# A change to a kernel

A Trainium2 kernel in Tile for eight cores. Each change is traced through the code before it is run; then its result is given, and at the end why.

## The inputs

From the reference program:

~~~python
D_MODEL = 1024
BATCH = 1
SEQ = 1024
DEPTH = 1
N_META = 16
BLOCK_Q = 128
META_PAD = BLOCK_Q - N_META
ATTN_HEADS = 8
HEAD_DIM = 64
ATTN_WIDTH = ATTN_HEADS * HEAD_DIM
CONV_GROUPS = 8
CONV_WIDTH = 512
CONV_K = 3
D_FF = 2816
NORM_EPS = 1e-6
IN_SPLITS = (ATTN_WIDTH, ATTN_WIDTH, ATTN_WIDTH, ATTN_HEADS,
             CONV_WIDTH, CONV_WIDTH, CONV_WIDTH, D_MODEL, D_MODEL)
IN_COLS = ATTN_WIDTH * 3 + ATTN_HEADS + CONV_WIDTH * 3 + D_MODEL * 2
kernel_name = "hybrid_fox_shortconv_macaron_layer"
_drawn_inputs = setup_float32
def setup_float32(seed: int = 0) -> dict:
    key = jax.random.key(0)
    ks = jax.random.split(key, 24)
    nrm = lambda k, shape, scale: jax.random.normal(k, shape, jnp.float32) * scale
    gain = lambda k: 1.0 + 0.05 * jax.random.normal(k, (DEPTH, D_MODEL), jnp.float32)
    return {
        "x": nrm(ks[0], (BATCH, SEQ, D_MODEL), 1.0),
        "meta_tokens": nrm(ks[1], (N_META, D_MODEL), 1.0),
        "w_in": nrm(ks[2], (DEPTH, D_MODEL, IN_COLS), D_MODEL ** -0.5),
        "b_forget": nrm(ks[3], (DEPTH, ATTN_HEADS), 0.1),
        "conv_w": nrm(ks[4], (DEPTH, CONV_K, CONV_WIDTH), CONV_K ** -0.5),
        "w_attn_branch": nrm(ks[5], (DEPTH, ATTN_WIDTH, D_MODEL), ATTN_WIDTH ** -0.5),
        "w_conv_branch": nrm(ks[6], (DEPTH, CONV_WIDTH, D_MODEL), CONV_WIDTH ** -0.5),
        "w_out": nrm(ks[7], (DEPTH, D_MODEL, D_MODEL), D_MODEL ** -0.5),
        "g_ffn1_pre": gain(ks[8]),
        "g_ffn1_post": gain(ks[9]),
        "w_ffn1_in": nrm(ks[10], (DEPTH, D_MODEL, 2 * D_FF), D_MODEL ** -0.5),
        "w_ffn1_out": nrm(ks[11], (DEPTH, D_FF, D_MODEL), D_FF ** -0.5),
        "g_mix_pre": gain(ks[12]),
        "g_mix_post": gain(ks[13]),
        "g_ffn2_pre": gain(ks[14]),
        "g_ffn2_post": gain(ks[15]),
        "w_ffn2_in": nrm(ks[16], (DEPTH, D_MODEL, 2 * D_FF), D_MODEL ** -0.5),
        "w_ffn2_out": nrm(ks[17], (DEPTH, D_FF, D_MODEL), D_FF ** -0.5),
    }
def setup_float32(seed=0):
    import zlib
    import numpy as np
    out = dict(_drawn_inputs(seed))
    spreads = {}
    factors = {'b_forget': 2.966, 'g_ffn2_post': 3.631}
    for name, (base, spread) in spreads.items():
        noise = np.random.default_rng([zlib.crc32(name.encode()), seed]).standard_normal(out[name].shape)
        drawn = base * np.exp(spread * noise) if base else spread * noise
        out[name] = __import__('jax').numpy.asarray(drawn.astype(out[name].dtype))
    for name, factor in factors.items():
        out[name] = (out[name] * factor).astype(out[name].dtype)
    return out
def setup_inputs():
    return {k: jnp.asarray(v).astype(jnp.bfloat16) for k, v in setup_float32(0).items()}
~~~

## The kernel

This version passes the check below. Parts that the changes do not touch are left out, as marked.

~~~python
import numpy as np
import ml_dtypes
import concourse.bass as bass
from concourse import mybir
from concourse.libnrt import PhysicalAddress, get_dma_mask_from_physical, logical_to_physical_core_id
FP = mybir.dt.float32
BF = mybir.dt.bfloat16
I32 = mybir.dt.int32
ACT = mybir.ActivationFunctionType
OP = mybir.AluOpType
AX = mybir.AxisListType
ET = mybir.EngineType
EPS = 1e-6
D = 1024
FH = 1408
NF = 11
T = 272
CHUNKS = ((0, 2), (2, 5), (5, 8), (8, 11))
def input_shard_spec():
    return {}
def _core_table():
    tab = np.zeros((8, 7, 8), np.float32)
# ... lines 23 to 35 left out
def _masks():
    out = np.zeros((4, 128, 4, 128), np.float32)
    q = np.arange(128)
    for m in range(4):
        for j in range(4):
            if j == m:
                out[m, :, j, :] = np.where(q[None, :] <= q[:, None], 0.0, 1e30)
            elif j > m:
                out[m, :, j, :] = 1e30
    return out.reshape(4, 128, 512).astype(ml_dtypes.bfloat16)
def kernel(tc, ins, outs):
    nc = tc.nc
    out_d = outs[0]
    pe, act, dve, pool, sp = nc.tensor, nc.scalar, nc.vector, nc.gpsimd, nc.sync
# ... lines 50 to 52 left out
    ):
        def st(shape, dt, name, tag=None, bufs=1):
            return sb.tile(shape, dt, name=name, tag=tag or name, bufs=bufs)
        def pmm(name, shape=(128, 512), dt=FP):
            return ps.tile(list(shape), dt, name=name, tag="b", bufs=7)
        def pT(name, shape=(128, 512), dt=FP):
            return ps.tile(list(shape), dt, name=name, tag="t", bufs=1)
# ... lines 60 to 67 left out
        xt = [st([128, D], BF, "xa"), st([128, D], BF, "xb"), st([16, D], BF, "xm", "mx2")]
        sp.dma_start(out=xt[0][:], in_=x_d[bass.ds(g * 128, 128), :])
        sp.dma_start(out=xt[2][:], in_=ins["meta_tokens"][:, :])
        ident = st([128, 128], BF, "ident")
        act.dma_start(out=ident[:], in_=ident_d[:, :])
        vecs1 = st([8, 128], BF, "vecs1")
        act.dma_start(out=vecs1[:], in_=ins["g_ffn1_pre"][0].rearrange("(k p) -> k p", p=128))
        act.preload_act_table(ACT.Silu)
        sp.dma_start(out=xt[1][:], in_=x_d[bass.ds(896 - g * 128, 128), :])
        pend, W = {}, {}
        last = [None]
        def mm(*args, **kw):
            last[0] = pe.matmul(*args, **kw)
        def piece(key, shape, tag, src, part=None):
            def go():
                if key not in W:
                    W[key] = st(shape, BF, "_".join(str(i) for i in key) if isinstance(key, tuple) else key, tag)
                t = W[key][:] if part is None else W[key][:, part]
                ins_ = sp.dma_start(out=t, in_=src)
                if last[0] is not None:
                    tc.add_manual_dep(ins_.ins, last[0].ins.name,
                                      mybir.DependencyInfo(mybir.DependencyClass.Sync, mybir.DependencyReason.DATA))
            pend.setdefault(key, []).append(go)
        def load(*keys):
            for k in keys:
                for go in pend.pop(k):
                    go()
        for n, name in ((1, "w_ffn1_in"), (2, "w_ffn2_in")):
            w = ins[name][0].rearrange("(k p) c -> p k c", p=128)
            for c, (lo, hi) in enumerate(CHUNKS):
                for ab in range(2):
                    piece((f"w{n}in", c, ab), [128, 8, 128 * (hi - lo)], f"win{c}{ab}",
                          w[:, :, bass.ds(f * FH + ab * 2816 + lo * 128, 128 * (hi - lo))])
        KCH = {1: CHUNKS, 2: [(i, min(i + 2, NF)) for i in range(0, NF, 2)]}
        KTAG = {1: [f"wout{c}" for c in range(4)], 2: ["wk", "wv", "wq", "wcc", "wci", "wcb"]}
# ... lines 103 to 106 left out
        def wout(n, k):
            c = [i for i, (lo, hi) in enumerate(KCH[n]) if lo <= k < hi][0]
            return W[f"w{n}out", c][:, k - KCH[n][c][0], :]
        WM = ((0, 4), (4, 8), (8, 11))
        for i, (lo, hi) in enumerate(WM):
            piece(("wm", i), [128, hi - lo, 256], ("tg0", "tg1", "mx0")[i],
                  ins["w_ffn1_out"][0][bass.ds(f * FH + lo * 128, 128 * (hi - lo)), bass.ds(g * 256, 256)].rearrange("(k p) c -> p k c", p=128))
        for ph, name, tag in (("f1", "g_ffn1_post", "gb"), ("mx", "g_mix_post", "xa"), ("f2", "g_ffn2_post", "xb")):
# ... lines 115 to 123 left out
        for name, key, tag in (("wba", "w_attn_branch", "wout0"), ("wbc", "w_conv_branch", "wout1")):
            for i, row in ((0, f * 256), (1, 256 - f * 256)):
                piece(name, [128, 4, 512], tag,
                      ins[key][0][bass.ds(row, 256), bass.ds(f * 512, 512)].rearrange("(k p) c -> p k c", p=128), slice(2 * i, 2 * i + 2))
        for i in range(2):
            piece(("wo", i), [128, 2, D], f"wout{2 + i}",
                  ins["w_out"][0][bass.ds(f * 512 + 256 * i, 256), :].rearrange("(k p) c -> p k c", p=128))
        for c in range(4):
            load(("w1in", c, 0), ("w1in", c, 1))
        load(*[("wm", i) for i in range(3)])
        load(*[("w1out", i) for i in range(4)])
        load(("gpost", "f1"))
        vecs = st([22, 128], BF, "vecs")
        for i, n in enumerate(("g_mix_pre", "g_ffn2_pre")):
            sp.dma_start(out=vecs[8 * i:8 * i + 8, :], in_=ins[n][0].rearrange("(k p) -> k p", p=128))
        for j in range(3):
            sp.dma_start(out=vecs[16 + 2 * j:18 + 2 * j, :],
                         in_=ins["conv_w"][0, j, bass.ds(f * 256, 256)].rearrange("(k p) -> k p", p=128))
        load("wf")
        bfb = st([128, 4], BF, "bfb")
        sp.dma_start(out=bfb[:], in_=ins["b_forget"][0:1, bass.ds(f * 4, 4)].to_broadcast([128, 4]))
        tab = st([128, 56], FP, "tab")
        sp.dma_start(out=tab[:], in_=tab_d[bass.ds(pid, 1), :].to_broadcast([128, 56]))
        tri = st([128, 128], FP, "tri")
        sp.dma_start(out=tri[:], in_=tri_d[:, :])
        onesf = st([128, 128], FP, "onesf")
        pool.memset(onesf[:], 1.0)
        warm = st([128, 512], BF, "warm", "hid1")
        dve.memset(warm[:], 0.0)
        h = [st([128, D], FP, "h0"), st([128, D], FP, "h1")]
        OFF, NT = (0, 144, 128), (128, 128, 16)
        CS = (slice(0, 144), slice(144, 272))
        CM = (slice(0, 128), slice(128, 272))
        LO = (0, 16)
        xn = st([128, 8, T], BF, "xn")
        KT = st([67, 8, 4, 128], BF, "KT")
        KM = st([67, 4, 16], BF, "KM")
        VT = st([128, 8, 256], BF, "VT")
        VM = st([16, 256], BF, "VM")
        bsall = [st([128, 8, 4], FP, f"bsall{s}") for s in range(2)]
# ... lines 164 to 175 left out
        ):
            sems = iter(cc.sems)
            def pair_send(dst, src):
                sem = next(sems)
                for arm in tc.SwitchCoreId([ET.Pool], n=128):
                    ph = arm.pa.phys
                    to = PhysicalAddress.from_phys(ph ^ 1)
                    cc.remote_dma(dst, src, remote_sem=sem, pid=to.pnc, routing_id=to.rid,
                                  dma_engine_mask=get_dma_mask_from_physical(ph, ph ^ 1))
                cc.wait_inc(sem, 16, acquire=[dst])
            def bcast(dst, src):
                sem = next(sems)
                inc = cc.remote_dma_broadcast_einops(dst, src, remote_sem=sem, repeat="R p f -> S p R f")
                cc.wait_inc(sem, inc, acquire=[dst])
            def mates(arm):
                r = arm.logical % 8
                base = arm.logical - r
                return r, [logical_to_physical_core_id(base + i, arm.node_id_4, trn_type="TRN2") for i in range(8)]
            def quad_masks(ph, targets):
                taken, res = 0, [0] * len(targets)
                for i in sorted(range(len(targets)), key=lambda i: bin(get_dma_mask_from_physical(ph, targets[i])).count("1")):
                    free = get_dma_mask_from_physical(ph, targets[i]) & ~taken
                    mine = [e for e in range(16) if free >> e & 1][:4]
                    assert len(mine) == 4
                    res[i] = sum(1 << e for e in mine)
                    taken |= res[i]
                return res
            def quad_send(parts, acquire):
                sem = next(sems)
                for arm in tc.SwitchCoreId([ET.Pool], n=512):
                    r, phys = mates(arm)
                    targets = [phys[2 * i + r % 2] for i in range(4)]
                    trs = []
                    for tp, mask in zip(targets, quad_masks(arm.pa.phys, targets)):
                        to = PhysicalAddress.from_phys(tp)
                        pcs = [([s], [bass.Dst(d, rid=to.rid, pnc=to.pnc, write_sem=sem.sem)]) for d, s in parts(r // 2)]
                        trs.append(bass.RemoteDMATransfer(dma_engine_mask=mask, pieces=pcs))
                    cc.remote_dma_fused(trs)
                cc.wait_inc(sem, 16, acquire=acquire)
            waiting = []
            def spawn(delay, gen):
                item = [delay, gen]
                waiting.append(item)
                return item
            def tick():
                for item in list(waiting):
                    if item[0] > 0:
                        item[0] -= 1
                    elif next(item[1], "end") == "end":
                        waiting.remove(item)
            def finish(*items):
                for item in items:
                    if item in waiting:
                        waiting.remove(item)
                        for _ in item[1]:
                            pass
            def bc(v, n):
                return v.unsqueeze(2).to_broadcast([128, v.shape[1], n])
            def kappa(mul):
                return 2 / (0.703952253 ** 3 * mul)
            def rstd(ss, n, mul, name, eng=pool):
                v, a, r = (st([128, 1], FP, f"{i}{name}", f"nw{i}", 3)[0:n, :] for i in "var")
                eng.tensor_scalar(v, ss[0:n, 0:1], EPS * kappa(mul) ** 2, ss[0:n, 1:2], OP.add, OP.add)
                eng.tensor_scalar(r.bitcast(I32), v.bitcast(I32), -0.5, float(0x5F1FFFF9), OP.mult, OP.add)
                eng.tensor_scalar(a, r, r, v, OP.mult, OP.mult)
                eng.tensor_scalar(r, a, -2.38924456, r, OP.add, OP.mult)
                eng.tensor_scalar(a, r, r, v, OP.mult, OP.mult)
                eng.tensor_scalar(r, a, -3 / 0.703952253 ** 2, r, OP.add, OP.mult)
                return r
            HALF = (slice(0, 512), slice(512, 1024))
            def sums(name):
                return st([128, 2], FP, f"ss{name}", "ss", 6)
            def sumsq(ss, src, n, c, mul, name):
                jk = st([128, 512], BF, f"jk{name}{c}", "jk", 2)
                act.activation(jk[0:n, :], src, ACT.Square, scale=kappa(mul) / 32.0, accum_out=ss[0:n, c:c + 1])
            def to_feat(xs, n, s, c, gain, tp):
                k = slice(4 * c, 4 * c + 4)
                for kk in range(4 * c, 4 * c + 4):
                    pe.transpose(tp[:, kk - 4 * c, 0:n], xs[0:n, kk * 128:(kk + 1) * 128], ident[0:n, 0:n])
                dve.tensor_tensor(xn[:, k, OFF[s]:OFF[s] + n], tp[:, :, 0:n], bc(gain[:, k], n), OP.mult)
            def feat_tiles(name):
                return [pmm(f"tp{name}{c}", (128, 4, 128), BF) for c in range(2)]
            def pre_norm(src, s, ss, gain, name):
                n = NT[s]
                r = rstd(ss, n, 1.0, name)
# ... lines 261 to 276 left out
            gv1 = st([128, 8], FP, "gv1")
            ssx = {s: sums(f"x{s}") for s in (0, 2, 1)}
            xs0 = {s: st([128, D], BF, f"xsx{s}", ("xs", "xs", "P")[s], 2) for s in (0, 2, 1)}
            r0 = {}
            for s in (0, 2, 1):
                pool.memset(ssx[s][:, 1:2], 0.0)
            jkx = st([128, D], BF, "jkx", "mx1")
            act.activation(jkx[:], xt[0][:], ACT.Square, scale=kappa(1.0) / 32.0, accum_out=ssx[0][:, 0:1])
            jkm = st([16, D], BF, "jkm", "PT", 2)
            dve.scalar_tensor_tensor(jkm[:], xt[2][:], kappa(1.0) ** 2 / D, xt[2][:], OP.mult, OP.mult, accum_out=ssx[2][0:16, 0:1])
            act.activation(jkx[:], xt[1][:], ACT.Square, scale=kappa(1.0) / 32.0, accum_out=ssx[1][:, 0:1])
            r0[0] = rstd(ssx[0], 128, 1.0, "x0", dve)
            r0[2] = rstd(ssx[2], 16, 1.0, "x2", pool)
            r0[1] = rstd(ssx[1], 128, 1.0, "x1", pool)
            for c in range(2):
                dve.tensor_scalar(xs0[0][:, HALF[c]], xt[0][:, HALF[c]], r0[0], None, OP.mult)
            dve.tensor_copy(gv1[:], gps[:, 0:8])
            act.mul(xs0[2][0:16, :], xt[2][:], r0[2])
            act.mul(xs0[1][:], xt[1][:], r0[1])
            def in_feat(s):
                tp = feat_tiles(f"x{s}")
                for c in range(2):
                    to_feat(xs0[s], NT[s], s, c, gv1, tp[c])
# ... lines 300 to 302 left out
            def ffn_in(ph, n_, m, s):
                c = [i for i, (lo, hi) in enumerate(CHUNKS) if lo <= m < hi][0]
                o = (m - CHUNKS[c][0]) * 128
                cs = CS[s] if ph == "f1" else slice(OFF[s], OFF[s] + 128)
                n = cs.stop - cs.start
                if m == 0:
                    hid[s] = st([128, NF, n], BF, f"hid{ph}{s}", f"hid{s}")
                pab = pmm(f"ab{ph}{m}{s}")
                for ab in range(2):
                    for k in range(8):
                        mm(pab[:, 256 * ab:256 * ab + n], W[f"w{n_}in", c, ab][:, k, o:o + 128], xn[:, k, cs], start=k == 0, stop=k == 7)
                sil = st([128, 144], BF, f"sil{ph}{m}{s}", "sil", 2)
                act.activation(sil[:, 0:n], pab[:, 0:n], ACT.Silu)
                dve.tensor_tensor(hid[s][:, m, :], sil[:, 0:n], pab[:, 256:256 + n], OP.mult)
            own = {}
            def proj_out(ph, s, c, nk, x, w, scale, tick=None):
                po = pmm(f"po{ph}{s}{c}")
                for k in range(nk):
# ... lines 321 to 324 left out
                if c:
                    dve.tensor_scalar(o[:], po[:], scale, None, OP.mult)
                else:
                    act.mul(o[:], po[:], scale)
                pair_send(rv[ph, s, c][:], o)
                own[s, c] = o
            def ffn_out(ph, n_, s, c, tick=None):
                proj_out(ph, s, c, NF, lambda k: hid[s][:, k, 0:128], lambda k: wout(n_, k), 1.0, tick)
            def post(ph, s, n, src, dst, mul, add, nxt):
                y = st([128, D], BF, f"y{ph}{s}", "P", 2)
                ss = sums(f"{ph}{s}")
                for c in range(2):
                    add(y, c)
                if s == 2:
                    yield
                for c in range(2):
                    sumsq(ss, y[0:n, HALF[c]], n, c, mul, f"{ph}{s}")
                yg = st([128, D], BF, f"yg{ph}{s}", "xs", 2)
                (pool if s == 2 else dve).tensor_tensor(yg[0:n, :], y[0:n, :], W["gpost", ph][0:n, :], OP.mult)
                yield
                r = rstd(ss, n, mul, f"{ph}{s}")
                yield
                if s == 2:
                    pool.tensor_scalar(yg[0:n, :], yg[0:n, :], r, None, OP.mult)
                    pool.tensor_tensor(dst[0:n, :], yg[0:n, :], src[0:n, :], OP.add)
                    yield
                    yield
                else:
                    for c in range(2):
                        dve.scalar_tensor_tensor(dst[:, HALF[c]], yg[0:n, HALF[c]], r, src[:, HALF[c]], OP.mult, OP.add)
                    yield
                if nxt is not None:
                    for c in range(2):
                        sumsq(nxt, dst[:, HALF[c]], n, c, 1.0, f"{ph}{s}n")
                    yield
            def pair_add(ph, s):
                def add(y, c):
                    dve.tensor_tensor(y[:, HALF[c]], own[s, c][:], rv[ph, s, c][:], OP.add)
                return add
            def chain_to(ph, s, src, dst, mul, gain):
                ss = sums(f"{ph}{s}n")
                yield from post(ph, s, 128, src, dst, mul, pair_add(ph, s), ss)
                yield from pre_norm(dst, s, ss, gain, f"{ph}{s}n")
            def meta_chain(gain):
                v = rvm[:].rearrange("p (g f) c -> p f g c", f=2)
                def add(y, c):
                    gs = slice(2 * c, 2 * c + 2)
                    pool.tensor_tensor(y[0:16, HALF[c]].rearrange("p (g c) -> p g c", g=2), v[:, 0, gs], v[:, 1, gs], OP.add)
                hm = st([16, D], BF, "hm", "mx1")
                ss = sums("mn")
                yield from post("f1", 2, 16, xt[2], hm, 0.5, add, ss)
                yield from pre_norm(hm, 2, ss, gain, "mn")
            ffn_in("f1", 1, 0, 0)
            in_feat(1)
            ffn_in("f1", 1, 1, 0)
            for m in range(2):
                ffn_in("f1", 1, m, 1)
            for m in range(2, 5):
                ffn_in("f1", 1, m, 0)
            for m in range(2, 5):
                ffn_in("f1", 1, m, 1)
            for m in range(5, 11):
                ffn_in("f1", 1, m, 0)
            for m in range(5, 7):
                ffn_in("f1", 1, m, 1)
            pm = pmm("pm")
            for k in range(NF):
# ... lines 392 to 395 left out
            for c in range(2):
                ffn_out("f1", 1, 0, c)
            gps2 = pmm("gps2", (128, 1024), BF)
            pe.transpose(gps2[:, 0:22], vecs[:], ident[0:22, 0:22])
            gv = st([128, 22], FP, "gv")
            act.copy(gv[:], gps2[:, 0:22])
            gmx, gf2, cw = gv[:, 0:8], gv[:, 8:16], gv[:, 16:22]
            cm = spawn(1, meta_chain(gmx))
            ca = spawn(3, chain_to("f1", 0, xt[0], h[0], 0.5, gmx))
            load("wk")
            for m in range(7, 11):
                ffn_in("f1", 1, m, 1)
                load(*(("wv", "wq"), ("wcc",), ("wci",), ("wcb", "wga"))[m - 7])
                tick()
            load("wgc")
            for c in range(2):
                ffn_out("f1", 1, 1, c, tick)
                tick()
            finish(ca)
            cb = spawn(4, chain_to("f1", 1, xt[1], h[1], 0.5, gmx))
            Ks = [st([67, 4, 128], BF, f"Ks{s}") for s in range(2)]
            Vs = [st([128, 256], BF, f"Vs{s}") for s in range(2)]
            Qt = [st([67, 4, 128], BF, f"Qt{s}") for s in range(2)]
            for s in range(2):
                pool.memset(Qt[s][64:67, :, :], -1.0)
            msum = st([128, 4], FP, "msum")
            tg = [st([128, 2, 4, 128], BF, f"tg{i}") for i in range(2)]
            ue = [st([128, 2, 130], BF, f"ue{i}") for i in range(2)]
            cbs = [st([128, 256], BF, f"cbs{i}") for i in range(2)]
            um = st([128, 4], BF, "um")
            tails = st([128, 8], BF, "tails")
            def wsum(src, row, n, name):
                tmp = st([128, n, 8], FP, f"wt{name}", "wt", 2)
                dst = st([128, n], FP, f"ws{name}", "ws", 6)
                dve.tensor_tensor(tmp[:], src, tab[:, 8 * row:8 * row + 8].unsqueeze(1).to_broadcast([128, n, 8]), OP.mult)
                dve.tensor_reduce(dst[:], tmp[:], AX.X, OP.add)
                return dst
            def forget(s):
                parts = ((1, 128), (2, 16)) if s else ((0, 128),)
                zp = pmm(f"zp{s}")
                for i, (t, n) in enumerate(parts):
                    for k in range(8):
                        mm(zp[0:n, 4 * i:4 * i + 4], xn[:, k, OFF[t]:OFF[t] + n], W["wf"][:, k, :], start=k == 0, stop=k == 7)
                zs = st([128, 8], FP, f"zs{s}", "zs")
                spl = st([128, 8], FP, f"spl{s}", "spl")
                for i, (t, n) in enumerate(parts):
                    dve.tensor_tensor(zs[0:n, 4 * i:4 * i + 4], zp[0:n, 4 * i:4 * i + 4], bfb[0:n, :], OP.add)
                for i, (t, n) in enumerate(parts):
                    act.activation(spl[0:n, 4 * i:4 * i + 4], zs[0:n, 4 * i:4 * i + 4], ACT.Softplus, scale=-1.0)
                yield
                yield
                cp = pmm(f"cp{s}")
                for i, (t, n) in enumerate(parts):
                    mm(cp[:, 8 * i:8 * i + 4], onesf[0:n, :], spl[0:n, 4 * i:4 * i + 4], start=True, stop=True)
                    mm(cp[0:n, 8 * i + 4:8 * i + 8], tri[0:n, 0:n], spl[0:n, 4 * i:4 * i + 4], start=True, stop=True)
                bss = st([128, 4], FP, f"bss{s}")
                cum = st([128, 8], FP, f"cum{s}", "cum")
                dve.tensor_copy(bss[:], cp[:, 0:4])
                for i, (t, n) in enumerate(parts):
                    dve.tensor_copy(cum[0:n, 4 * i:4 * i + 4], cp[0:n, 8 * i + 4:8 * i + 8])
                if s:
                    dve.tensor_copy(msum[:], cp[:, 8:12])
                bcast(bsall[s][:], bss[:])
                yield
                yield
                yield
                yield
                G = st([128, 8], FP, f"G{s}", "G")
                bsv = [b[:].rearrange("p r h -> p h r") for b in bsall]
                ws_ = [wsum(bsv[i], row, 4, f"g{s}{i}") for i, row in (((0, 1), (1, 2)) if s else ((0, 0),))]
                prev = cum
                for w in ws_:
                    dve.tensor_tensor(G[:, 0:4], prev[:, 0:4], w[:], OP.add)
                    prev = G
                if s:
                    dve.tensor_tensor(G[0:16, 4:8], cum[0:16, 4:8], msum[0:16, :], OP.subtract)
                aug = st([128, 8, 3], BF, f"aug{s}", "aug")
                g1 = st([128, 8], FP, f"g1{s}", "g1")
                for i, (t, n) in enumerate(parts):
                    q = slice(4 * i, 4 * i + 4)
                    dve.tensor_copy(aug[0:n, q, 0], G[0:n, q])
                    dve.tensor_tensor(g1[0:n, q], G[0:n, q], aug[0:n, q, 0], OP.subtract)
                    dve.tensor_copy(aug[0:n, q, 1], g1[0:n, q])
                    dve.tensor_tensor(aug[0:n, q, 2], g1[0:n, q], aug[0:n, q, 1], OP.subtract)
                yield
                for i, (t, n) in enumerate(parts):
                    ap_ = pmm(f"augp{s}{i}")
                    for hh in range(4):
                        mm(ap_[64:67, n * hh:n * hh + n], aug[0:n, 4 * i + hh, :], ident[0:n, 0:n], start=True, stop=True)
                    dst = KM if i else Ks[s]
                    dve.tensor_copy(dst[64:67, :, :], ap_[64:67, 0:4 * n].rearrange("p (h n) -> p h n", h=4))
                blk = (lambda gg: gg) if s == 0 else (lambda gg: 7 - gg)
                quad_send(lambda gg: [(KT[:, blk(gg)], Ks[s][:]), (VT[:, blk(gg), :], Vs[s][:])],
                          [KT[:, 0:4], VT[:, 0:4]] if s == 0 else [KT[:, 4:8], VT[:, 4:8]])
            def proj(name, w, m, cs):
                p = pmm(name)
                n = cs.stop - cs.start
                for k in range(8):
                    mm(p[:, 0:n], w[:, k, m * 128:(m + 1) * 128], xn[:, k, cs], start=k == 0, stop=k == 7)
                return p
            def k_unit(s, m):
                kp = proj(f"kp{s}{m}", W["wk"], m, CM[s])
                for hh in range(2):
                    eng = act.copy if hh else dve.tensor_copy
                    eng(Ks[s][0:64, 2 * m + hh, :], kp[64 * hh:64 * hh + 64, LO[s]:LO[s] + 128])
                    if s:
                        eng(KM[0:64, 2 * m + hh, :], kp[64 * hh:64 * hh + 64, 0:16])
            def v_unit(t):
                vp = pmm(f"vp{t}")
                n = NT[t]
                for k in range(8):
                    mm(vp[0:n, 0:256], xn[:, k, OFF[t]:OFF[t] + n], W["wv"][:, k, :], start=k == 0, stop=k == 7)
                act.copy((Vs + [VM])[t][:], vp[0:n, 0:256])
            def q_unit(s, m):
                qp = proj(f"qp{s}{m}", W["wq"], m, slice(OFF[s], OFF[s] + 128))
                for hh in range(2):
                    if hh:
                        act.mul(Qt[s][0:64, 2 * m + hh, :], qp[64 * hh:64 * hh + 64, 0:128], -0.125)
                    else:
                        dve.tensor_scalar(Qt[s][0:64, 2 * m + hh, :], qp[64 * hh:64 * hh + 64, 0:128], -0.125, None, OP.mult)
# ... lines 516 to 529 left out
            def gate_unit(s, i, m):
                gp = proj(f"gp{i}{m}{s}", (W["wga"], W["wgc"])[i], m, slice(OFF[s], OFF[s] + 128))
                act.activation(tg[i][:, s, m, :], gp[:, 0:128], ACT.Tanh, scale=0.5)
            zc = st([128, 2, 2, 128], BF, "zc")
            def conv_out():
                tv = tlall[:].rearrange("p r (s x) -> p s x r", s=2)
                ha = wsum(tv[:, 0], 3, 4, "ta")
                wm_ = st([128, 4], FP, "wmt")
                dve.tensor_tensor(wm_[:], um[:], tab[:, 48:49].to_broadcast([128, 4]), OP.mult)
                dve.tensor_tensor(ha[:], ha[:], wm_[:], OP.add)
                hb = wsum(tv[:, 0], 4, 4, "tb0")
                hb2 = wsum(tv[:, 1], 5, 4, "tb1")
                dve.tensor_tensor(hb[:], hb[:], hb2[:], OP.add)
                for i in range(2):
                    dve.tensor_copy(ue[i][:, 0, 0:2], ha[:, 2 * i:2 * i + 2])
                    dve.tensor_copy(ue[i][:, 1, 0:2], hb[:, 2 * i:2 * i + 2])
                yield
                for i in range(2):
                    cy = st([128, 2, 128], BF, f"cy{i}", "cy", 2)
                    dve.tensor_scalar(cy[:], ue[i][:, :, 0:128], cw[:, i:i + 1], None, OP.mult)
                    dve.scalar_tensor_tensor(cy[:], ue[i][:, :, 1:129], cw[:, 2 + i:3 + i], cy[:], OP.mult, OP.add)
                    dve.scalar_tensor_tensor(cy[:], ue[i][:, :, 2:130], cw[:, 4 + i:5 + i], cy[:], OP.mult, OP.add)
                    dve.tensor_tensor(zc[:, :, i, :], cy[:], cbs[i][:].rearrange("p (b n) -> p b n", b=2), OP.mult)
                    yield
                pair_send(zcr[:], zc)
            def mix_proj(s, loads):
                fg = spawn(0, forget(s))
                tick()
                units = [lambda m=m: k_unit(s, m) for m in range(2)] + [lambda: v_unit(s)]
                if s:
                    units.append(lambda: v_unit(2))
                units += [lambda m=m: q_unit(s, m) for m in range(2)] + [lambda i=i: conv_unit(s, i) for i in range(2)]
                for i, u in enumerate(units):
                    load(*loads.get(i, ()))
                    u()
                    tick()
                return fg
            fa = mix_proj(0, {2: [("w2in", 0, 0)], 4: [("w2in", 0, 1)], 6: [("w2in", 1, 0)]})
            for i in range(2):
                for m in range(4):
                    gate_unit(0, i, m)
                    if m == 1:
                        load((("w2in", 1, 1), "maskA")[i])
                    tick()
            load("maskB")
            finish(fa, cb, cm)
            fb = mix_proj(1, {0: ["wba"], 2: ["wbc"], 4: [("wo", 0)], 6: [("wo", 1)]})
            load(("gpost", "mx"), ("gpost", "f2"))
            bcast(tlall[:], tails[:])
            co = spawn(4, conv_out())
            ms, m0, lsum, P, oz, opp = {}, {}, {}, {}, {}, {}
            def meta_scores(b):
                mp = pmm(f"mp{b}")
                for hh in range(4):
                    mm(mp[:, 16 * hh:16 * hh + 16], Qt[b][:, hh, :], KM[:, hh, :], start=True, stop=True)
                ms[b] = st([128, 4, 16], FP, f"ms{b}")
                act.copy(ms[b][:], mp[:, 0:64].rearrange("p (u k) -> p u k", u=4))
                m0[b] = st([128, 4], FP, f"m0{b}")
                dve.tensor_reduce(m0[b][:], ms[b][:], AX.X, OP.min)
                lsum[b] = st([128, 4, 3], FP, f"lsum{b}")
                oz[b] = st([128, 2, 128], BF, f"oz{b}")
            def att_s(b, hh):
                nb = 4 + 4 * b
                u = f"{b}{hh}"
                S = [pmm(f"S{u}{q}") for q in range(1 + b)]
                mq = st([128, 2], FP, f"mq{u}", "mq", 2)
                for q in range(1 + b):
                    masked = q == b
                    mm(S[q][:], Qt[b][:, hh, :], KT[:, 4 * q:4 * q + 4, hh, :], start=True, stop=not masked)
                    if masked:
                        mm(S[q][:], ident[:], W["mask" + "AB"[b]][:], start=False, stop=True)
                    dve.tensor_reduce(mq[:, q:q + 1], S[q][:], AX.X, OP.min)
                nm, ri = (st([128, 1], FP, f"{i}{u}", i, 2) for i in ("nm", "ri"))
                dve.tensor_scalar(nm[:], mq[:, 0:1], m0[b][:, hh:hh + 1], mq[:, b:b + 1], OP.min, OP.min)
                p = st([128, 128 * nb + 16], BF, f"P{u}", "P", 2)
                for q in range(1 + b):
                    act.activation(p[:, 512 * q:512 * q + 512], S[q][:], ACT.Exp, bias=nm[:], scale=-1.0, accum_out=lsum[b][:, hh, q + 1:q + 2])
                act.activation(p[:, 128 * nb:128 * nb + 16], ms[b][:, hh, :], ACT.Exp, bias=nm[:], scale=-1.0, accum_out=lsum[b][:, hh, 0:1])
                P[b, hh] = p, ri
            def att_n(b, hh):
                p, ri = P[b, hh]
                ls = lsum[b][:, hh, :]
                if b:
                    dve.tensor_scalar(ri[:], ls[:, 0:1], ls[:, 1:2], ls[:, 2:3], OP.add, OP.add)
                else:
                    dve.tensor_tensor(ri[:], ls[:, 0:1], ls[:, 1:2], OP.add)
                dve.reciprocal(ri[:], ri[:])
                dve.tensor_scalar(p[:], p[:], ri[:], None, OP.mult)
            def att_t(b, hh):
                nb = 4 + 4 * b
                u = f"{b}{hh}"
                p = P[b, hh][0]
                pt = st([128, 9, 128], BF, f"PT{u}", "PT", 2)
                for q in range(1 + b):
                    tp = pmm(f"ptp{u}{q}", (128, 8, 128), BF)
                    for j in range(4):
                        last[0] = pe.transpose(tp[:, j, :], p[:, (4 * q + j) * 128:(4 * q + j + 1) * 128], ident[:])
                    if q == 0:
                        pe.transpose(tp[0:16, 4, :], p[:, 128 * nb:128 * nb + 16], ident[:])
                    eng = dve.tensor_copy if q == b else act.copy
                    eng(pt[:, 4 * q:4 * q + 4, :], tp[:, 0:4, :])
                    if q == 0:
                        act.copy(pt[0:16, 8, :], tp[0:16, 4, :])
                if hh % 2 == 0:
                    opp[b] = pT(f"op{u}")
                at = opp[b][64 * (hh % 2):64 * (hh % 2) + 64, 0:128]
                for kb in range(nb):
                    mm(at, VT[:, kb, hh * 64:(hh + 1) * 64], pt[:, kb, :], start=kb == 0, stop=False)
                mm(at, VM[:, hh * 64:(hh + 1) * 64], pt[0:16, 8, :], start=False, stop=True)
                if hh % 2:
                    act.copy(oz[b][:, hh // 2, :], opp[b][:, 0:128])
            mxt = {}
            def branch(b):
                br = [pmm(f"br{b}{i}") for i in range(2)]
                for i, w in enumerate((W["wba"], W["wbc"])):
                    for m in range(4):
                        for k in range(4):
                            if i:
                                src = zc[:, b, k, :] if k < 2 else zcr[:, b, k - 2, :]
                            else:
                                src = oz[b][:, k, :] if k < 2 else ozr[b][:, k - 2, :]
                            mm(br[i][:, 128 * m:128 * m + 128], w[:, k, m * 128:(m + 1) * 128], src,
                                      start=k == 0, stop=k == 3)
                mx = [st([128, 512], BF if i == 2 else FP, f"mx{i}{b}", f"mx{i}") for i in range(3)]
                for i in range(2):
                    dve.scalar_tensor_tensor(mx[i][:], tg[i][:, b].rearrange("p m n -> p (m n)"), 1.0,
                                             br[i][:], OP.add, OP.mult)
                dve.tensor_tensor(mx[2][:], mx[0][:], mx[1][:], OP.add)
                mxt[b] = mx[2]
            def w_out(b):
                for c in range(2):
                    proj_out("mx", b, c, 4, lambda k: mxt[b][:, k * 128:(k + 1) * 128], lambda k: W["wo", k // 2][:, k % 2, :], 0.5)
            finish(fa)
            meta_scores(0)
            att_s(0, 0)
            att_s(0, 1)
            att_n(0, 0)
            load(("w2out", 0), ("w2out", 1))
            tick()
            att_s(0, 2)
            att_n(0, 1)
            att_t(0, 0)
            tick()
            att_s(0, 3)
            att_n(0, 2)
            att_t(0, 1)
            load(("w2out", 2))
            tick()
            finish(fb)
            meta_scores(1)
            att_s(1, 0)
            att_n(0, 3)
            att_t(0, 2)
            tick()
            att_t(0, 3)
            pair_send(ozr[0][:], oz[0])
            load(("w2out", 3))
            att_s(1, 1)
            att_n(1, 0)
            tick()
            finish(co)
            att_t(1, 0)
            load(("w2out", 4))
            att_s(1, 2)
            att_n(1, 1)
            att_t(1, 1)
            load(("w2out", 5))
            branch(0)
            att_s(1, 3)
            att_n(1, 2)
            w_out(0)
            cA = spawn(2, chain_to("mx", 0, h[0], h[0], 1.0, gf2))
            att_t(1, 2)
            load(("w2in", 2, 0))
            tick()
            att_n(1, 3)
            att_t(1, 3)
            pair_send(ozr[1][:], oz[1])
            tick()
            for i in range(2):
                for m in range(4):
                    gate_unit(1, i, m)
                    tick()
                if i == 0:
                    load(("w2in", 2, 1))
            branch(1)
            load(("w2in", 3, 0))
            finish(cA)
            ffn_in("f2", 2, 0, 0)
            w_out(1)
            cB = spawn(4, chain_to("mx", 1, h[1], h[1], 1.0, gf2))
            for m in range(1, NF):
                ffn_in("f2", 2, m, 0)
                if m == 1:
                    load(("w2in", 3, 1))
                tick()
            for c in range(2):
                ffn_out("f2", 2, 0, c)
                tick()
            finish(cB)
            def send_out(b):
                o = st([128, D], BF, f"otok{b}", f"mx{b}")
                yield from post("f2", b, 128, h[b], o, 0.5, pair_add("f2", b), None)
                sem = next(sems)
                for arm in tc.SwitchCoreId([ET.Pool, ET.SP], n=512):
                    r, phys = mates(arm)
                    to = PhysicalAddress.from_phys(phys[0])
                    gg, half = r // 2, slice(64 * (r % 2), 64 * (r % 2) + 64)
                    blk = gg if b == 0 else 7 - gg
                    cc.remote_dma(outbuf[half, blk, :], o[half, :], remote_sem=sem, pid=to.pnc, routing_id=to.rid,
                                  dma_engine_mask=quad_masks(arm.pa.phys, [phys[0]])[0])
                    if r == 0:
                        cc.wait_inc(sem, 4 * 8, acquire=[outbuf[:, 4 * b:4 * b + 4, :]])
                        sp.dma_start(out=out_d[0][512 * b:512 * b + 512, :].rearrange("(b p) c -> p b c", p=128),
                                     in_=outbuf[:, 4 * b:4 * b + 4, :])
            oA = spawn(4, send_out(0))
            for m in range(NF):
                ffn_in("f2", 2, m, 1)
                tick()
            for c in range(2):
                ffn_out("f2", 2, 1, c)
            finish(oA)
            for _ in send_out(1):
                pass
~~~

## The check

Each version is built for the chip and then run in the instruction-level simulator with its race detector on. The run must end, and the outputs must be finite and agree with the reference within bounds. A version can fail by a data race, a semaphore race, a deadlock, NaN or inf, wrong values, a read of memory that it has not written, or a refusal by the build. The simulator fills memory that was never written with NaN and refuses most reads of bytes that still belong to an earlier tile. Tile gives a tile its slot at its first write; tiles of one tag take their slots in the order in which the code first writes them, while other ready work may be reordered; a deadlock over slots is found when the kernel is built.

## Change 1, to the kernel above

~~~diff
--- before.py
+++ after.py
@@ -83,8 +83,14 @@
                 if key not in W:
                     W[key] = st(shape, BF, "_".join(str(i) for i in key) if isinstance(key, tuple) else key, tag)
                 t = W[key][:] if part is None else W[key][:, part]
-                ins_ = sp.dma_start(out=t, in_=src)
-                if last[0] is not None:
+                if last[0] is None:
+                    sp.dma_start(out=t, in_=src)
+                    return
+                n = t.shape[1] if len(t.shape) == 3 else 1
+                step = max(1, n * 1024 // max(1024, int(np.prod(t.shape[1:]))))
+                for lo in range(0, n, step):
+                    k = slice(lo, min(lo + step, n)) if n > 1 else slice(None)
+                    ins_ = sp.dma_start(out=t[:, k], in_=src[:, k])
                     tc.add_manual_dep(ins_.ins, last[0].ins.name,
                                       mybir.DependencyInfo(mybir.DependencyClass.Sync, mybir.DependencyReason.DATA))
             pend.setdefault(key, []).append(go)
@@ -139,7 +145,7 @@
         for j in range(3):
             sp.dma_start(out=vecs[16 + 2 * j:18 + 2 * j, :],
                          in_=ins["conv_w"][0, j, bass.ds(f * 256, 256)].rearrange("(k p) -> k p", p=128))
-        load("wf")
+        load("wf", "wk", "wv")
         bfb = st([128, 4], BF, "bfb")
         sp.dma_start(out=bfb[:], in_=ins["b_forget"][0:1, bass.ds(f * 4, 4)].to_broadcast([128, 4]))
         tab = st([128, 56], FP, "tab")
@@ -213,8 +219,8 @@
                     cc.remote_dma_fused(trs)
                 cc.wait_inc(sem, 16, acquire=acquire)
             waiting = []
-            def spawn(delay, gen):
-                item = [delay, gen]
+            def spawn(delay, gen, stride=1):
+                item = [delay, gen, stride]
                 waiting.append(item)
                 return item
             def tick():
@@ -223,6 +229,8 @@
                         item[0] -= 1
                     elif next(item[1], "end") == "end":
                         waiting.remove(item)
+                    else:
+                        item[0] = item[2] - 1
             def finish(*items):
                 for item in items:
                     if item in waiting:
@@ -233,7 +241,7 @@
                 return v.unsqueeze(2).to_broadcast([128, v.shape[1], n])
             def kappa(mul):
                 return 2 / (0.703952253 ** 3 * mul)
-            def rstd(ss, n, mul, name, eng=pool):
+            def rstd(ss, n, mul, name, eng=dve):
                 v, a, r = (st([128, 1], FP, f"{i}{name}", f"nw{i}", 3)[0:n, :] for i in "var")
                 eng.tensor_scalar(v, ss[0:n, 0:1], EPS * kappa(mul) ** 2, ss[0:n, 1:2], OP.add, OP.add)
                 eng.tensor_scalar(r.bitcast(I32), v.bitcast(I32), -0.5, float(0x5F1FFFF9), OP.mult, OP.add)
@@ -285,7 +293,7 @@
             jkm = st([16, D], BF, "jkm", "PT", 2)
             dve.scalar_tensor_tensor(jkm[:], xt[2][:], kappa(1.0) ** 2 / D, xt[2][:], OP.mult, OP.mult, accum_out=ssx[2][0:16, 0:1])
             act.activation(jkx[:], xt[1][:], ACT.Square, scale=kappa(1.0) / 32.0, accum_out=ssx[1][:, 0:1])
-            r0[0] = rstd(ssx[0], 128, 1.0, "x0", dve)
+            r0[0] = rstd(ssx[0], 128, 1.0, "x0")
             r0[2] = rstd(ssx[2], 16, 1.0, "x2", pool)
             r0[1] = rstd(ssx[1], 128, 1.0, "x1", pool)
             for c in range(2):
@@ -335,24 +343,16 @@
                 ss = sums(f"{ph}{s}")
                 for c in range(2):
                     add(y, c)
-                if s == 2:
-                    yield
                 for c in range(2):
                     sumsq(ss, y[0:n, HALF[c]], n, c, mul, f"{ph}{s}")
                 yg = st([128, D], BF, f"yg{ph}{s}", "xs", 2)
-                (pool if s == 2 else dve).tensor_tensor(yg[0:n, :], y[0:n, :], W["gpost", ph][0:n, :], OP.mult)
+                dve.tensor_tensor(yg[0:n, :], y[0:n, :], W["gpost", ph][0:n, :], OP.mult)
                 yield
                 r = rstd(ss, n, mul, f"{ph}{s}")
                 yield
-                if s == 2:
-                    pool.tensor_scalar(yg[0:n, :], yg[0:n, :], r, None, OP.mult)
-                    pool.tensor_tensor(dst[0:n, :], yg[0:n, :], src[0:n, :], OP.add)
-                    yield
-                    yield
-                else:
-                    for c in range(2):
-                        dve.scalar_tensor_tensor(dst[:, HALF[c]], yg[0:n, HALF[c]], r, src[:, HALF[c]], OP.mult, OP.add)
-                    yield
+                for c in range(2):
+                    dve.scalar_tensor_tensor(dst[0:n, HALF[c]], yg[0:n, HALF[c]], r, src[0:n, HALF[c]], OP.mult, OP.add)
+                yield
                 if nxt is not None:
                     for c in range(2):
                         sumsq(nxt, dst[:, HALF[c]], n, c, 1.0, f"{ph}{s}n")
@@ -369,7 +369,7 @@
                 v = rvm[:].rearrange("p (g f) c -> p f g c", f=2)
                 def add(y, c):
                     gs = slice(2 * c, 2 * c + 2)
-                    pool.tensor_tensor(y[0:16, HALF[c]].rearrange("p (g c) -> p g c", g=2), v[:, 0, gs], v[:, 1, gs], OP.add)
+                    dve.tensor_tensor(y[0:16, HALF[c]].rearrange("p (g c) -> p g c", g=2), v[:, 0, gs], v[:, 1, gs], OP.add)
                 hm = st([16, D], BF, "hm", "mx1")
                 ss = sums("mn")
                 yield from post("f1", 2, 16, xt[2], hm, 0.5, add, ss)
@@ -400,19 +400,17 @@
             gv = st([128, 22], FP, "gv")
             act.copy(gv[:], gps2[:, 0:22])
             gmx, gf2, cw = gv[:, 0:8], gv[:, 8:16], gv[:, 16:22]
-            cm = spawn(1, meta_chain(gmx))
-            ca = spawn(3, chain_to("f1", 0, xt[0], h[0], 0.5, gmx))
-            load("wk")
+            cm = spawn(0, meta_chain(gmx))
+            ca = spawn(2, chain_to("f1", 0, xt[0], h[0], 0.5, gmx))
             for m in range(7, 11):
                 ffn_in("f1", 1, m, 1)
-                load(*(("wv", "wq"), ("wcc",), ("wci",), ("wcb", "wga"))[m - 7])
+                load(*(("wq",), ("wcc",), ("wci",), ("wcb",))[m - 7])
                 tick()
-            load("wgc")
             for c in range(2):
                 ffn_out("f1", 1, 1, c, tick)
                 tick()
-            finish(ca)
-            cb = spawn(4, chain_to("f1", 1, xt[1], h[1], 0.5, gmx))
+            finish(cm, ca)
+            cb = spawn(4, chain_to("f1", 1, xt[1], h[1], 0.5, gmx), 2)
             Ks = [st([67, 4, 128], BF, f"Ks{s}") for s in range(2)]
             Vs = [st([128, 256], BF, f"Vs{s}") for s in range(2)]
             Qt = [st([67, 4, 128], BF, f"Qt{s}") for s in range(2)]
@@ -442,8 +440,8 @@
                     dve.tensor_tensor(zs[0:n, 4 * i:4 * i + 4], zp[0:n, 4 * i:4 * i + 4], bfb[0:n, :], OP.add)
                 for i, (t, n) in enumerate(parts):
                     act.activation(spl[0:n, 4 * i:4 * i + 4], zs[0:n, 4 * i:4 * i + 4], ACT.Softplus, scale=-1.0)
-                yield
-                yield
+                for _ in range(4):
+                    yield
                 cp = pmm(f"cp{s}")
                 for i, (t, n) in enumerate(parts):
                     mm(cp[:, 8 * i:8 * i + 4], onesf[0:n, :], spl[0:n, 4 * i:4 * i + 4], start=True, stop=True)
@@ -456,34 +454,39 @@
                 if s:
                     dve.tensor_copy(msum[:], cp[:, 8:12])
                 bcast(bsall[s][:], bss[:])
-                yield
-                yield
-                yield
-                yield
                 G = st([128, 8], FP, f"G{s}", "G")
-                bsv = [b[:].rearrange("p r h -> p h r") for b in bsall]
-                ws_ = [wsum(bsv[i], row, 4, f"g{s}{i}") for i, row in (((0, 1), (1, 2)) if s else ((0, 0),))]
-                prev = cum
-                for w in ws_:
-                    dve.tensor_tensor(G[:, 0:4], prev[:, 0:4], w[:], OP.add)
-                    prev = G
-                if s:
-                    dve.tensor_tensor(G[0:16, 4:8], cum[0:16, 4:8], msum[0:16, :], OP.subtract)
                 aug = st([128, 8, 3], BF, f"aug{s}", "aug")
                 g1 = st([128, 8], FP, f"g1{s}", "g1")
-                for i, (t, n) in enumerate(parts):
+                def split(i, n):
                     q = slice(4 * i, 4 * i + 4)
                     dve.tensor_copy(aug[0:n, q, 0], G[0:n, q])
                     dve.tensor_tensor(g1[0:n, q], G[0:n, q], aug[0:n, q, 0], OP.subtract)
                     dve.tensor_copy(aug[0:n, q, 1], g1[0:n, q])
                     dve.tensor_tensor(aug[0:n, q, 2], g1[0:n, q], aug[0:n, q, 1], OP.subtract)
-                yield
-                for i, (t, n) in enumerate(parts):
+                def place(i, n, dst):
                     ap_ = pmm(f"augp{s}{i}")
                     for hh in range(4):
                         mm(ap_[64:67, n * hh:n * hh + n], aug[0:n, 4 * i + hh, :], ident[0:n, 0:n], start=True, stop=True)
-                    dst = KM if i else Ks[s]
                     dve.tensor_copy(dst[64:67, :, :], ap_[64:67, 0:4 * n].rearrange("p (h n) -> p h n", h=4))
+                if s:
+                    dve.tensor_tensor(G[0:16, 4:8], cum[0:16, 4:8], msum[0:16, :], OP.subtract)
+                    split(1, 16)
+                yield
+                yield
+                if s:
+                    place(1, 16, KM)
+                for _ in range(3):
+                    yield
+                bsv = [b[:].rearrange("p r h -> p h r") for b in bsall]
+                prev = cum
+                for i, row in (((0, 1), (1, 2)) if s else ((0, 0),)):
+                    w = wsum(bsv[i], row, 4, f"g{s}{i}")
+                    dve.tensor_tensor(G[:, 0:4], prev[:, 0:4], w[:], OP.add)
+                    prev = G
+                split(0, 128)
+                for _ in range(3):
+                    yield
+                place(0, 128, Ks[s])
                 blk = (lambda gg: gg) if s == 0 else (lambda gg: 7 - gg)
                 quad_send(lambda gg: [(KT[:, blk(gg)], Ks[s][:]), (VT[:, blk(gg), :], Vs[s][:])],
                           [KT[:, 0:4], VT[:, 0:4]] if s == 0 else [KT[:, 4:8], VT[:, 4:8]])
@@ -564,17 +567,16 @@
                     u()
                     tick()
                 return fg
-            fa = mix_proj(0, {2: [("w2in", 0, 0)], 4: [("w2in", 0, 1)], 6: [("w2in", 1, 0)]})
+            fa = mix_proj(0, {0: ["wga"], 2: ["wgc"], 6: ["maskA", "maskB"]})
             for i in range(2):
                 for m in range(4):
                     gate_unit(0, i, m)
                     if m == 1:
-                        load((("w2in", 1, 1), "maskA")[i])
+                        load(("w2in", 0, i))
                     tick()
-            load("maskB")
-            finish(fa, cb, cm)
-            fb = mix_proj(1, {0: ["wba"], 2: ["wbc"], 4: [("wo", 0)], 6: [("wo", 1)]})
-            load(("gpost", "mx"), ("gpost", "f2"))
+            finish(fa, cb)
+            fb = mix_proj(1, {0: ["wba"], 2: ["wbc"], 4: [("wo", 0)], 6: [("wo", 1)], 7: [("gpost", "mx"), ("gpost", "f2")]})
+            load(("w2in", 1, 0))
             bcast(tlall[:], tails[:])
             co = spawn(4, conv_out())
             ms, m0, lsum, P, oz, opp = {}, {}, {}, {}, {}, {}
@@ -664,7 +666,7 @@
             att_s(0, 0)
             att_s(0, 1)
             att_n(0, 0)
-            load(("w2out", 0), ("w2out", 1))
+            load(("w2in", 1, 1))
             tick()
             att_s(0, 2)
             att_n(0, 1)
@@ -673,7 +675,7 @@
             att_s(0, 3)
             att_n(0, 2)
             att_t(0, 1)
-            load(("w2out", 2))
+            load(("w2out", 0))
             tick()
             finish(fb)
             meta_scores(1)
@@ -683,24 +685,24 @@
             tick()
             att_t(0, 3)
             pair_send(ozr[0][:], oz[0])
-            load(("w2out", 3))
+            load(("w2out", 1))
             att_s(1, 1)
             att_n(1, 0)
             tick()
             finish(co)
             att_t(1, 0)
-            load(("w2out", 4))
+            load(("w2out", 2))
             att_s(1, 2)
             att_n(1, 1)
             att_t(1, 1)
-            load(("w2out", 5))
+            load(("w2in", 2, 0))
             branch(0)
             att_s(1, 3)
             att_n(1, 2)
             w_out(0)
             cA = spawn(2, chain_to("mx", 0, h[0], h[0], 1.0, gf2))
             att_t(1, 2)
-            load(("w2in", 2, 0))
+            load(("w2in", 2, 1))
             tick()
             att_n(1, 3)
             att_t(1, 3)
@@ -710,8 +712,6 @@
                 for m in range(4):
                     gate_unit(1, i, m)
                     tick()
-                if i == 0:
-                    load(("w2in", 2, 1))
             branch(1)
             load(("w2in", 3, 0))
             finish(cA)
@@ -720,8 +720,8 @@
             cB = spawn(4, chain_to("mx", 1, h[1], h[1], 1.0, gf2))
             for m in range(1, NF):
                 ffn_in("f2", 2, m, 0)
-                if m == 1:
-                    load(("w2in", 3, 1))
+                if m in (1, 3, 5, 7):
+                    load((("w2in", 3, 1), ("w2out", 3), ("w2out", 4), ("w2out", 5))[m // 2])
                 tick()
             for c in range(2):
                 ffn_out("f2", 2, 0, c)
@@ -742,7 +742,7 @@
                         cc.wait_inc(sem, 4 * 8, acquire=[outbuf[:, 4 * b:4 * b + 4, :]])
                         sp.dma_start(out=out_d[0][512 * b:512 * b + 512, :].rearrange("(b p) c -> p b c", p=128),
                                      in_=outbuf[:, 4 * b:4 * b + 4, :])
-            oA = spawn(4, send_out(0))
+            oA = spawn(2, send_out(0))
             for m in range(NF):
                 ffn_in("f2", 2, m, 1)
                 tick()
~~~

### Trace

1. Hunks in order.
 - `piece`: loads issued after the first matmul split into several `sp.dma_start` along dim 1, each with the manual edge.
 - "wk" and "wv" load beside "wf".
 - `spawn` and `tick` gain a stride.
 - `rstd` defaults to `dve`; `r0[0]` follows that default, `r0[2]` and `r0[1]` stay on `pool`.
 - `post` and the meta `add` move from Pool to Vector and lose yields (tags "P", "xs", "jk", "ss").
 - cm/ca delays become 0/2, load order changes, `finish(cm, ca)` comes earlier, cb has stride 2.
 - `forget` is split into `split` and `place`, with more yields (G, aug, g1, KM, Ks, PSUM tag "b").
 - wga, wgc, masks, gpost, w2in and w2out loads move; oA delay becomes 2.

2. `piece` arithmetic. For `[128, 8, 256]`, prod is 2048 and step = 8192//2048 = 4: slices 0:4 and 4:8. For `[128, 8, 384]`, step = 8192//3072 = 2, so 0:2, 2:4, 4:6, 6:8. For `[128, 2, 1024]`, step 1, two DMAs. The last w2out chunk (10, 11) is `[128, 1, 1024]`: n = 1, one trip, `k = slice(None)`. A 2-D gpost `[128, D]` gives n = 1 and the whole row. For wba halves t is `[128, 2, 512]`, step 2048//1024 = 2, one DMA. Does the union cover each tile? Yes: `range(0, n, step)` with `min(lo + step, n)`. Source and destination take the same slice, and `src` is already laid out "p k c". Each part writes disjoint columns of one tile, and readers depend on all overlapping writers.

3. Can the manual edge close a cycle? The target is `last[0]`, a matmul already written in the code, so it can depend only on earlier loads. The early path returns without an edge, as before.

4. "wk" and "wv" early. `KTAG[2]` gives these tag names to w2out 0 and 1, loaded later. Their `piece` calls lie in left-out lines; the printed loads all follow the printed registrations. Their readers, `k_unit` and `v_unit` for s = 1, precede `load(("w2out", 0))`, which comes after `att_t(0, 1)`. No inversion in the printed lines.

5. Every key loaded once and before use? `mix_proj(0)` has 2+1+2+2 = 7 units, indices 0 to 6; keys 0, 2, 6 exist. `mix_proj(1)` has 8 units, so key 7 exists. w2in: (0,0) and (0,1) in gate passes, (1,0) after `mix_proj(1)`, (1,1), (2,0), (2,1), (3,0), then (3,1) at m = 1; chunk 3 is first read at m = 8. The tuple index m//2 for m = 1, 3, 5, 7 is 0, 1, 2, 3, so w2out 3, 4, 5 load before `ffn_out("f2", 2, 0, c)`. w2out 0, 1, 2 load in the attention. wga is in before `gate_unit(0, ...)`. Complete.

6. Do moved loads overwrite live data? gpost "mx" takes "xa": xt[0] is last read by ca, finished. gpost "f2" takes "xb": xt[1] is last read by cb, drained by `finish(fa, cb)`. w2in tags win{c}{ab} follow f1 reads ending at m = 10. The tags of wga, wgc and the masks are in left-out lines. No printed line ties them to a conflicting tile.

7. Meta chain on Vector: who orders the rvm read? Its arrival and wait sit in left-out lines before the `spawn`; Tile adds the semaphore for the new reading engine. Could Vector stall for ever? cm first runs at the tick after `ffn_in("f1", 1, 7, 1)`, and all pm sends precede it in every core's code, so no peer needs this core's later Vector work for that send. Operands: `y[0:16, HALF[c]]` as `[16, 2, 256]`, `v[:, 0, gs]` likewise; `dst[0:n]`, `yg[0:n]`, `src[0:n]` start at partition 0, so there is no quadrant mismatch. xt[2] and hm have 16 rows and n = 16, so `dst[0:n, HALF[c]]` fits.

8. `rstd` on Vector: the same five `tensor_scalar` forms already ran on `dve` for `r0[0]`, with a constant and one fp32 pointer scalar. The Trainium skill's VectorE page gives FP32 internal compute with integers converted, exact only below 2^24; the seed near 1.6e9 is therefore a rounded approximation, an error tiny beside that of the starting guess. Consecutive dependent Vector operations need semaphores, and Tile supplies them.

9. Slots of "xs" (2), run by hand. Tick 1: cm makes yg. Tick 3: cm consumes its yg, then ca makes its own. Tick 4: cm does its `nxt` sums; its normalised tile, in left-out `pre_norm`, comes later and can take cm's old slot. Tick 5: ca's yg is consumed. ca's next tile therefore finds a slot. cb starts only after `finish(cm, ca)`. Each y in "P" is consumed in its own step, now without the yield between. "nw" holds 3 and each chain keeps one r at a time. No slot cycle follows.

10. xn overwrites. cm writes columns 128:144, ca 0:128, both within f1 half 1, which reads `CS[1]` = 144:272. `ffn_in("f1", 1, m, 0)` has ended. cb writes 144:272 after the last f1 matmul on it. Clean.

11. Stride. After a step `item[0] = item[2] - 1`: 0 for stride 1, so every tick as before; 1 for cb, so every other tick. `finish` drains whatever remains, and `finish(fa, cb)` precedes `mix_proj(1)`, which reads xn 128:272.

12. `forget(1)` and KM. `meta_scores(0)` reads `KM[:, hh, :]`, all 67 rows, before `finish(fb)`. Is `place(1, 16, KM)` written by then? `mix_proj(1)` gives 1 + 8 + 2 = 11 ticks, two of them inside `conv_unit`. Calls 1 to 4 reach the four yields; call 5 runs cp, `bcast`, G[0:16, 4:8] and `split(1, 16)`; call 6 reaches the second yield; call 7 runs `place(1, 16, KM)`. Seven is at most eleven, so rows 64:67 are written in time. Rows 0:64 come from `k_unit(1, m)`, units 0 and 1. Closed with four ticks to spare.

13. Rest of `forget`. G[:, 0:4] is first written from `cum` plus w, then accumulated; `split(0, 128)` follows both rows. aug columns 4:8 are read by `place(1)` before `split(0)` writes 0:4, disjoint. Call 10 does the sums, call 13 `place(0)` and `quad_send`; 11 ticks plus three in the attention make 14, so both are done before `finish(fb)` and `att_s(1, 0)`. Ks rows 0:64 and Vs are written by then. For s = 0, `finish(fa, cb)` precedes `att_s(0, 0)`. G, aug and cum have one buffer, but fa has ended before fb starts. The `place` matmuls all have start and stop set, so shared `has_written` bits lose nothing.

14. Semaphores. The number of `next(sems)` calls is unchanged, and the code order is the same on every core, so each semaphore keeps one send and one wait. oA at delay 2 runs after `ffn_out("f2", 2, 0, c)`; own[0, c] is not rewritten afterwards, and otok0 takes "mx0" after `branch(0)`'s tile is dead.

15. Weighing: no printed line gives a fault. The riskiest new access is the KM read in `meta_scores(0)`, closed by the seventh call to `forget(1)` within eleven ticks. What remains open are the tags and registrations in left-out lines. A pass is forecast.

Verdict before the run: it passes the check (chance of passing: 87 in 100).

### Result

The version passed the check.

## Why change 1 passed

A near version read memory that it had not written, or went out of bounds:

~~~text
concourse.bass_interp.WorkerFailure: Worker process crashed during simulation: 1 (exit code 1), 2 (exit code 1), 3 (exit code 1), 4 (exit code 1), 5 (exit code 1), 6 (exit code 1), 7 (exit code 1), 8 (exit code 1)
Worker 1 raised RuntimeError: Attempt to read data for sbuf tensor KM_171 (id: 40) accessed memory that's partially uninitialized
(The other workers' errors are in this exception's `raised`, and on stderr.)
~~~

From that version to this one:

~~~diff
--- before.py
+++ after.py
@@ -455,18 +455,8 @@
                     dve.tensor_copy(msum[:], cp[:, 8:12])
                 bcast(bsall[s][:], bss[:])
-                for _ in range(5):
-                    yield
                 G = st([128, 8], FP, f"G{s}", "G")
-                bsv = [b[:].rearrange("p r h -> p h r") for b in bsall]
-                ws_ = [wsum(bsv[i], row, 4, f"g{s}{i}") for i, row in (((0, 1), (1, 2)) if s else ((0, 0),))]
-                prev = cum
-                for w in ws_:
-                    dve.tensor_tensor(G[:, 0:4], prev[:, 0:4], w[:], OP.add)
-                    prev = G
-                if s:
-                    dve.tensor_tensor(G[0:16, 4:8], cum[0:16, 4:8], msum[0:16, :], OP.subtract)
                 aug = st([128, 8, 3], BF, f"aug{s}", "aug")
                 g1 = st([128, 8], FP, f"g1{s}", "g1")
-                for i, (t, n) in enumerate(parts):
+                def split(i, n):
                     q = slice(4 * i, 4 * i + 4)
                     dve.tensor_copy(aug[0:n, q, 0], G[0:n, q])
@@ -474,12 +464,28 @@
                     dve.tensor_copy(aug[0:n, q, 1], g1[0:n, q])
                     dve.tensor_tensor(aug[0:n, q, 2], g1[0:n, q], aug[0:n, q, 1], OP.subtract)
-                for _ in range(3):
-                    yield
-                for i, (t, n) in enumerate(parts):
+                def place(i, n, dst):
                     ap_ = pmm(f"augp{s}{i}")
                     for hh in range(4):
                         mm(ap_[64:67, n * hh:n * hh + n], aug[0:n, 4 * i + hh, :], ident[0:n, 0:n], start=True, stop=True)
-                    dst = KM if i else Ks[s]
                     dve.tensor_copy(dst[64:67, :, :], ap_[64:67, 0:4 * n].rearrange("p (h n) -> p h n", h=4))
+                if s:
+                    dve.tensor_tensor(G[0:16, 4:8], cum[0:16, 4:8], msum[0:16, :], OP.subtract)
+                    split(1, 16)
+                yield
+                yield
+                if s:
+                    place(1, 16, KM)
+                for _ in range(3):
+                    yield
+                bsv = [b[:].rearrange("p r h -> p h r") for b in bsall]
+                prev = cum
+                for i, row in (((0, 1), (1, 2)) if s else ((0, 0),)):
+                    w = wsum(bsv[i], row, 4, f"g{s}{i}")
+                    dve.tensor_tensor(G[:, 0:4], prev[:, 0:4], w[:], OP.add)
+                    prev = G
+                split(0, 128)
+                for _ in range(3):
+                    yield
+                place(0, 128, Ks[s])
                 blk = (lambda gg: gg) if s == 0 else (lambda gg: 7 - gg)
                 quad_send(lambda gg: [(KT[:, blk(gg)], Ks[s][:]), (VT[:, blk(gg), :], Vs[s][:])],
~~~

`forget(1)` is spawned at the start of `mix_proj(1)`. By `meta_scores(0)` it has had one tick plus eight unit ticks plus one inside each of the two `conv_unit` calls: eleven calls. `meta_scores(0)` reads `KM[:, hh, :]`, all 67 rows, and `finish(fb)` comes only later. Rows 0:64 come from `k_unit(1, m)`; rows 64:67 come only from the copy in `place(1, 16, KM)`.

Four yields take calls 1 to 4. Call 5 runs `split(1, 16)`, and call 7 runs `place(1, 16, KM)`, four calls inside the limit.

The near version kept the meta columns with the block sums. After the same four yields came five, then three, so the copy into KM fell on call 13. The code then wrote `meta_scores(0)` before that copy, and dependencies follow code order, so the read saw rows 64:67 unwritten. The message names `KM_171` and "partially uninitialized". It does not name the reader, but `meta_scores` holds the only printed reads of KM, and `meta_scores(1)` comes after `finish(fb)`, so the read is the one in `meta_scores(0)`.

The meta columns need only `cum` and `msum`, not the broadcast, so placing them early is sound. In the starting kernel, two, four and one yields put the copy on call 8. The deciding rule, that never-written memory may as a rule not be read, comes from the stated check and the message; the counts come from the code.

On a chip. No chip run of this version is shown, and a pass in the simulator leaves that open.

The trace in hindsight. The forecast was right. Step 12 decided it: the seventh call against eleven, recounted and correct, and the near run failed on exactly that KM read. Step 13's call 13 and fourteen ticks before `finish(fb)` also recount correctly.

Step 8 is false in "the same five `tensor_scalar` forms": `rstd` has six. It is also false in "a constant and one fp32 pointer scalar": the two `a` lines take two pointer scalars, `r` and `v`, and the bit-seed line takes two constants.

Step 14 stops short on "mx0": `branch(1)` takes that tag after `branch(0)`, so the tile that must be dead before otok0 is `branch(1)`'s. It is, since it is last read inside `branch(1)`.

Steps 4, 6, 7 and 9 leaned partly on left-out lines: registrations, gate and mask tags, the pm sends, and `pre_norm`. The pass settles, for the simulator, that these raised no reported fault.

To carry over. When yields are added to a generator driven by ticks, count the calls made before each reader that precedes its `finish`. Check that every row the reader takes is written by then, including rows written by a different routine.
